# A change to a kernel

A Trainium2 kernel in raw Bass. Each change is traced through the code before it is run; then its result is given, and at the end why.

## The inputs

From the reference program:

~~~python
D_MODEL = 1024
BATCH = 1
SEQ = 256
DEPTH = 2
N_MEM = 256
N_MIXERS = 2
D_MIX = D_MODEL
XA_HEADS = 4
XA_HEAD_DIM = D_MODEL // 16
D_XA = XA_HEADS * XA_HEAD_DIM
D_TOK = D_MIX - D_XA
CONV_WIDTH = 3
ML_HEADS = 4
ML_HEAD_DIM = D_TOK // ML_HEADS
ML_CHUNK = 64
QK_CONV_WIDTH = 4
D_FF = 256 * int(math.ceil(8 * D_MODEL / 3 / 256))
LN_EPS = 1e-5
DEEPNORM_ALPHA = (2.0 * DEPTH) ** 0.25
DEEPNORM_BETA = (8.0 * DEPTH) ** -0.25
N_CONV_LAYERS = (DEPTH + 1) // 2
N_MLSTM_LAYERS = DEPTH // 2
D_IN_CONV = 3 * D_TOK + D_XA
D_IN_MLSTM = 4 * D_TOK + 2 * ML_HEADS + D_XA
DEPTH_2 = 1
CHUNK = 64
MAX_STREAM_CHUNKS = 64
POOL_WINDOWS = (2, 4, 8, 16)
POOL_GROUPS = len(POOL_WINDOWS)
D_POOL = D_MODEL // 2
POOL_GW = D_POOL // POOL_GROUPS
D_CONV = D_MODEL // 2
CONV_WIDTH_2 = 31
N_HEADS = 8
QK_NOPE = 64
QK_ROPE = 32
V_HEAD = 64
Q_LORA = 384
KV_LORA = 256
ROPE_THETA = 10000.0
Q_BLOCK = 128
N_BRANCH = 3
OFF_CONV = D_POOL
OFF_Q = OFF_CONV + 2 * D_CONV
N_EXPERTS = 16
def setup_inputs(seed=0):
    out = dict(first_inputs(seed))
    for name, value in second_inputs(seed + 1).items():
        if name != "x":
            out[name + "_2"] = value
    return out
def setup_inputs(seed=0):
    import zlib
    import numpy as np
    out = dict(_drawn_inputs(seed))
    spreads = {}
    factors = {'head_norm_g': 4.162,
     'b_gate_2': 2.727,
     'conv_b_2': 3.393,
     'conv_ln_g_2': 3.398,
     'conv_ln_b_2': 8.0,
     'q_norm_g_2': 8.0,
     'kv_norm_g_2': 4.369,
     'ln2_b_2': 2.796,
     'pool_scale_2': 5.841}
    for name, (base, spread) in spreads.items():
        noise = np.random.default_rng([zlib.crc32(name.encode()), seed]).standard_normal(out[name].shape)
        drawn = base * np.exp(spread * noise) if base else spread * noise
        out[name] = jnp.asarray(drawn.astype(out[name].dtype))
    for name, factor in factors.items():
        out[name] = (out[name] * factor).astype(out[name].dtype)
    return out
~~~

## The kernel

This version passes the check below. Parts that the changes do not touch are left out, as marked.

~~~python
import collections
import math
from contextlib import ExitStack
import numpy as np
import concourse.bass as bass
from concourse import mybir
from concourse.alu_op_type import AluOpType as ALU
D = 1024
T = 256
FF = 2816
NEXP = 16
NG = 4
# ... lines 13 to 48 left out
            tiles.append(("w_in_conv", (0,), 0, 8, n, n + 256))
    mixed(0)
    first_ffn(0, 1)
    memory(1, 0)
    first_ffn(1, 0)
    memory(1, 1)
    tiles.append(("w_gates", (), 0, 8, 0, 36))
    tiles.append(("w_in_mlstm", (0,), 0, 8, 3080, 3336))
    rows("w_in_mlstm", (0,), 8, 1536, 2304)
    for j in range(3):
        for part in range(2):
            n = 768 * part + 256 * j
            tiles.append(("w_in_mlstm", (0,), 0, 8, n, n + 256))
    rows("w_in_mlstm", (0,), 8, 2304, 3072)
    mixed(1)
    first_ffn(1, 1)
    rows("w_in_2", (0,), 8, 1536, 2208)
    for j in range(2):
        for part in range(2):
            n = 512 + 512 * part + 256 * j
            tiles.append(("w_in_2", (0,), 0, 8, n, n + 256))
    rows("w_in_2", (0,), 8, 0, 512, 4)
    tiles.append(("w_uq_2", (0,), 0, 3, 0, 512))
    tiles.append(("w_uq_2", (0,), 0, 3, 512, 768))
    tiles.append(("w_ukv_2", (0,), 0, 2, 0, D))
    def gates(b):
        for j in range(4):
            n = 2208 + 1024 * b + 256 * j
            tiles.append(("w_in_2", (0,), 0, 8, n, n + 256))
    def proj(name):
        for j in range(2):
            tiles.append((name, (0,), 0, 4, 512 * j, 512 * j + 512))
    gates(0)
    proj("pool_proj_2")
    gates(1)
    gates(2)
    proj("mla_proj_2")
    proj("conv_proj_2")
    rows("w_out_2", (0,), 8, 0, D)
    tiles.append(("ple_proj_2", (0,), 0, 2, 0, D))
    return tiles
def tile_width(t):
    return (t[3] - t[2]) * (t[5] - t[4])
PARAMS = [("conv_w", 18), ("qkconv", 48), ("conv_dw", 124), ("conv_b", 4), ("conv_g", 4), ("conv_lb", 4),
          ("b_gate", 24), ("pool_scale", 4), ("q_g", 3), ("kv_g", 2), ("pool_w", 512),
          ("ident", 128), ("mask", 384), ("invf", 16), ("b_gates", 1)]
POFF = {}
_o = 0
for _n, _w in PARAMS:
    POFF[_n] = (_o, _o + _w)
    _o += _w
NPAR = _o
ROWS = 8 + 16 + 768
NR, NS, LOOK, OPEN = 4, 4, 2, 0
CHUNKS = FF // 256
AR = 10500
FIXED = 4
RANKED = NEXP - FIXED
HALVES = [[(0, 64, q), (64, 128, q + 1)] for q in (0, 2, 5, 7, 9)]
PIECES = HALVES + [[(32 * i, 32 * i + 32, 4) for i in range(3)] + [(96, 128, 11)], [(32 * i, 32 * i + 32, 12 + i) for i in range(4)]]
ROOM = 4 * [64] + [96] + 6 * [64] + 5 * [32]
JOBS, PASSES = len(PIECES), 4
WSLOTS = 15
LATE = (2 * 512, 3 * 512, 4 * 512)
ONCE = (0, 8, 12, 17)
EROWS = 768
def halved(v, n, j):
    return (v, n, j) == (0, JOBS - 1, 5)
def job_columns(n):
    return sorted({q for _, _, q in PIECES[n]})
def group_jobs(G):
    return range(2 * G - 1, 2 * G + 1) if G else range(1)
def group_of(n):
    return (n + 1) // 2
def group_at(n):
    return 128 * ((n - 1) % 2) if n else 0
GROUPS = JOBS // 2 + 1
def spans(n):
    out = {}
    for p0, p1, q in PIECES[n]:
# ... lines 129 to 135 stand in the diff
        if n < JOBS:
            order.extend((n, q, j) for j in js for q in job_columns(n))
    def gate(*cs):
        order.extend(("gate", 0, c) for c in cs if gated)
    gate(0)
    parts(0, 0, 1, 2, 3, 4, 5)
    parts(1, 0, 1, 2, 3)
    for n in range(2, JOBS + 1):
        parts(n, 0, 1)
        parts(n - 1, 4, 5)
        if n in GATE_AT:
            gate(GATE_AT[n])
        parts(n, 2, 3)
    return order
class Signal:
    def __init__(self, sem, step=1):
        self.sem, self.step, self.value, self.after, self.dry = sem, step, 0, {}, True
    def up(self, *events):
        self.value += self.step
        for event in events:
            self.after[event] = self.value
        return self.sem, self.step
    def at(self, *event):
        return self.sem, self.after.get(event, self.step) if self.dry else self.after[event]
    def now(self):
        return self.sem, max(self.value, self.step)
    def mark(self, *event):
        self.after[event] = self.value
    def knows(self, *event):
        return event in self.after
Pass = collections.namedtuple("Pass", "pe act dve whi_made wlo_made")
class Need:
    def __init__(self, e):
        self.e, self.met = e, {}
    def wait_ge(self, sem, value):
        if self.met.get(id(sem), 0) < value:
            self.e.wait_ge(sem, value)
            self.met[id(sem)] = value
class Counting:
    def __getattr__(self, name):
        return lambda *a, **k: self
    def __enter__(self):
        return self
    def __exit__(self, *a):
        return False
class Stream:
    def __init__(self, prepare, end):
        self.prepare, self.taken, self.made, self.end = prepare, 0, 0, end
    def upto(self, i):
        while self.made <= min(i, self.end - 1):
            self.prepare(self.made)
            self.made += 1
    def tile(self, look=LOOK):
        self.upto(self.taken + look)
        self.taken += 1
    def ahead(self, look=LOOK):
        self.upto(self.taken + look - 1)
    def rows(self, ntile, hook={}, tail=False, opened=False):
        for group in row_groups(ntile, tail, opened):
            if not (opened and group[0] == 0):
                for i in range(len(group)):
                    self.tile(LOOK + len(group) - 1 - i)
            for j in group:
                if j in hook:
                    hook[j]()
def row_groups(ntile, tail, opened):
    groups = [[j] for j in range(ntile)]
    if opened:
        groups = [[0, 1]] + groups[2:]
    if tail:
        groups = groups[:-2] + [[ntile - 2, ntile - 1]]
    return groups
def blocks(ap, n):
    return ap.rearrange("p (b n) -> p b n", n=n)
def flat3(z):
    return z.rearrange("p b n -> p (b n)")
EARLY = (("ffn_w_gate", (0, 0), 0, 8, 0, 256), ("ffn_w_up", (0, 0), 0, 8, 0, 256))
def part_cuts(t):
    kb = t[3] - t[2]
    if t in EARLY:
# ... lines 216 to 224 left out
def program(nc, A, out):
# ... lines 226 to 229 left out
    with ctx:
# ... lines 231 to 460 left out
        def tensor(e):
# ... lines 462 to 480 left out
            def claim(b, *key):
                if b in holder:
                    need.wait_ge(*emptied(holder[b]))
                holder[b] = key
                place[key] = bank_t[b]
                return bank_t[b]
            def bank(*key):
                st["bank"] += 1
                return claim((st["bank"] - 1) % 4, *key)
# ... lines 490 to 557 left out
            def big_rows(tag, name, ntile, hi, lo, wait, splits=((0, 512), (512, 1024)), n0=None, hook={}, tail=False, amid=(), first_amid=(),
                         opened=None, turns={}):
                y = opened["y"] if opened else [claim(4 + j, "y", tag, j) for j in range(2)]
                outs = [[(y[i][:, 0:c1 - c0], c0, c1) for i, (c0, c1) in enumerate(splits)], None]
                for group in row_groups(ntile, tail, opened):
                    begun = opened and group[0] == 0
                    ws = opened["w"] if begun else [Tile(name, n0) for _ in group]
                    for t in range(1 if begun else 0, 2):
                        if (group[0], t) in turns:
                            turns[group[0], t]()
                        if outs[t] is None:
                            y = [claim(6 + j, "y", tag, 2 + j) for j in range(2)]
# ... lines 570 to 595 left out
            def ffn(f, n, opened=None):
# ... lines 597 to 604 left out
                for c in range(CHUNKS):
# ... lines 606 to 614 left out
                    if 0 < c < CHUNKS - 1:
                        w, d = Tile("ffn_w_down"), pend.pop(0)
                        y = y or [claim(4 + j, "y", ("ffn", f), j) for j in range(4)]
# ... lines 618 to 661 left out
            def values(l, pair):
                b = claim(4, "mixedT", l) if pair == 0 else place["mixedT", l]
# ... lines 664 to 681 left out
            def mlstm_mixer():
# ... lines 683 to 694 left out
                def weights(i):
                    b = claim(5 + i, "decay", i)
# ... lines 697 to 768 left out
            latents = {"w": [Tile("w_in_2"), Tile("w_in_2")], "y": [claim(4 + j, "y", "latent", j) for j in range(2)]}
# ... lines 770 to 778 left out
            def latents_turned():
                for n, blks in enumerate(LATENT_BANKS):
                    b = claim((4, 6, 5)[n], "latentT", n)
# ... lines 782 to 813 left out
            y = [claim(4 + j, "y", "uq", j) for j in range(4)]
# ... lines 815 to 845 left out
                    pool_groups()
            project("pool_proj_2", mhi[:, 0:4, :], mlo[:, 0:4, :], lambda k: need.wait_ge(*dve.at("poolT", 3)),
                    [claim(4 + j, "y", "pool", j) for j in range(4)])
            def turn_qk(h):
                b = bank("qkT", h)
                need.wait_ge(*dve.at("rope"))
                need.wait_ge(*act.at("kf", 1))
                for n, src in enumerate((qf, kf)):
                    for t in range(2):
                        ins = tr(b[0:96, 256 * n + 128 * t:256 * n + 128 * t + 128], src[:, t, h, :], 128)
                ins.then_inc(*pe.up(("bank", ("qkT", h))))
            def scores(h):
                i = h % 2
                b = claim(6 + i, "scores", h)
                need.wait_ge(*act.at("qkT", h))
                mm(b[:, 0:128], qkT[i][:, 0, 0:128], qkT[i][:, 1, 0:128], True, True)
                ins = mm(b[:, 128:384], qkT[i][:, 0, 128:256], qkT[i][:, 1, :], True, True)
                ins.then_inc(*pe.up(("bank", ("scores", h))))
            def turn_p(h):
                b = bank("pT", h)
                need.wait_ge(*act.at("S", h))
                for n in range(3):
                    ins = tr(b[:, 128 * n:128 * n + 128], S[h % 3][:, 128 * n:128 * n + 128], 128)
                ins.then_inc(*pe.up(("bank", ("pT", h))))
            def values(h):
                p = pTb[h % 2]
                if h == 0:
                    for t in range(2):
                        claim(4 + t, "heads", t)
                o = [place["heads", t] for t in range(2)]
                need.wait_ge(*act.at("pT", h))
                mm(o[0][:, 64 * h:64 * h + 64], p[:, 0:128], va_s[:, 0, h, :], True, True)
                mm(o[1][:, 64 * h:64 * h + 64], p[:, 128:256], va_s[:, 0, h, :], True, False)
                mm(o[1][:, 64 * h:64 * h + 64], p[:, 256:384], va_s[:, 1, h, :], False, True).then_inc(*pe.up(("values", h)))
            for step in range(12):
                for back, stage in ((4, values), (3, turn_p), (1, scores), (0, turn_qk)):
                    if 0 <= step - back < 8:
                        stage(step - back)
                gate_half()
            gate_half()
            b = bank("mean")
            need.wait_ge(*pool.at("ones"))
            for k in range(4):
                need.wait_ge(*dve.at("tap", k, 30))
                ins = mm(b[:, 0:256], ones, ca[:, k, :], k == 0, k == 3)
            ins.then_inc(*pe.up(("bank", ("mean",))))
            gate_half()
            gate_half()
            for q in range(2):
                b = bank("headsT", q)
                need.wait_ge(*dve.at("empty", ("heads", 1)))
                for k in range(2):
                    for t in range(2):
                        ins = tr(b[:, 256 * k + 128 * t:256 * k + 128 * t + 128], ob_s[:, t, 128 * (2 * q + k):128 * (2 * q + k) + 128], 128)
                ins.then_inc(*pe.up(("bank", ("headsT", q))))
            b = bank("var")
            need.wait_ge(*act.at("sq"))
            for t in range(2):
                for k in range(4):
                    ins = mm(b[:, t:t + 1], sq[:, k, 128 * t:128 * t + 128], ones[:, 0:1], k == 0, k == 3)
            ins.then_inc(*pe.up(("bank", ("var",))))
            gate_half()
            b = bank("rstd")
            need.wait_ge(*dve.at("dg"))
            mm(b[:, 0:256], ones, dg, True, True).then_inc(*pe.up(("bank", ("rstd",))))
            assert gate["n"] == 24
            project("mla_proj_2", mhi[:, 0:4, :], mlo[:, 0:4, :], lambda k: need.wait_ge(*dve.at("headsT", 1)),
                    [claim(4 + j, "y", "mla", j) for j in range(4)])
            project("conv_proj_2", mhi[:, 4:8, :], mlo[:, 4:8, :], lambda k: need.wait_ge(*dve.at("convT")),
                    [bank("convp", j) for j in range(4)])
            big_rows("out2", "w_out_2", 4, mhi, mlo, lambda j, k: need.wait_ge(*dve.at("merged", j)), tail=True)
            def affinities(t):
                if t == 0:
                    claim(4, "router")
                b = place["router",]
                need.wait_ge(*router_in.at("router"))
                for k in range(8):
                    need.wait_ge(*act.at("xT7", t, k // 4))
                    ins = mm(b[:, 16 * t:16 * t + 16], xT7[:, k, 128 * t:128 * t + 128], wr[:, k, :], k == 0, k == 7)
                if t:
                    ins.then_inc(*pe.up(("bank", ("router",))))
            def gate_part(c, t, at=None, step=None):
                if t == 0:
                    claim((7, 4, 6, 4)[c], "pleg", c)
                b = place["pleg", c]
                i = enumber[0]["gate", 0, c]
                need.wait_ge(*slot_in[i_slot(0, i)].at("we", 0, i))
                w = blocks(wslots[i_slot(0, i)], T)
                for k in range(8):
                    if k == at:
                        step()
                    ins = mm(b[:, 256 * t:256 * t + 256], xT7[:, k, 128 * t:128 * t + 128], w[:, k, :], k == 0, k == 7)
                if t:
                    ins.then_inc(*pe.up(("bank", ("pleg", c)), ("used", 0, "gate", c)))
            turned(7, 0)
            w = Tile("ple_proj_2")
            def embedded(t, n):
                b = bank("ple", t, n)
                rows_of(w, t, hhi[:, 0, :, :], hlo[:, 0, :, :], 0, [(b[:, :], 512 * n, 512 * n + 512)], True, True,
                        lambda k: need.wait_ge(*dve.at("pT")), [[("bank", ("ple", t, n))] + ([w.used()] if t and n else [])])
            embedded(0, 0)
            embedded(0, 1)
            affinities(0)
            turned(7, 1)
            embedded(1, 0)
            affinities(1)
            embedded(1, 1)
            def placing():
                b = bank("places")
                need.wait_ge(*dve.at("chosen"))
                need.wait_ge(*pool.at("earlier"))
                mm(b[:, 0:16], earlier, oh1[:, 0, :], True, True)
                mm(b[:, 16:32], earlier, oh1[:, 1, :], True, False)
                mm(b[:, 16:32], allone, oh1[:, 0, :], False, True)
                mm(b[:, 32:48], allone, oh1[:, 0, :], True, False)
                mm(b[:, 32:48], allone, oh1[:, 1, :], False, True).then_inc(*pe.up(("bank", ("places",))))
            def spread():
                b = bank("placesT")
                need.wait_ge(*dve.at("columns"))
                for t in range(2):
                    ins = tr(b[0:16, 128 * t:128 * t + 128], posq[:, t, :], 128)
                ins.then_inc(*pe.up(("bank", ("placesT",))))
            gate_part(0, 0)
            gate_part(0, 1, 2, placing)
            def experts(v, s):
                def job(n):
                    return JOBS * v + n
                def weights_in(n, q, j, width=D):
                    i = enumber[v][n, q, j]
                    need.wait_ge(*slot_in[i_slot(v, i)].at("we", v, i))
                    return blocks(wslots[i_slot(v, i)], width)
                def gather(G):
                    need.wait_ge(*s.dve.at("pick", v, G))
                    for t in range(2):
                        need.wait_ge(*dve.at("token", t))
                    w_ = 128 * len(group_jobs(G))
                    for q in range(4):
                        b = bank("gather", v, G, q)
                        for k in range(2):
                            c = 128 * (2 * q + k)
                            for z, src in enumerate((tok_hi, tok_lo)):
                                for t in range(2):
                                    ins = mm(b[:, 256 * k:256 * k + w_], src[:, t, c:c + 128], gsel[:, t, 0:w_], z == 0 and t == 0,
                                             z == 1 and t == 1)
                        ins.then_inc(*s.pe.up(("bank", ("gather", v, G, q))))
                def weighted(G):
                    b = bank("weights", v, G)
                    need.wait_ge(*dve.at("columns"))
                    for i, n in enumerate(group_jobs(G)):
                        c = group_at(n)
                        for p0, p1, q in PIECES[n]:
                            for t in range(2):
                                ins = mm(b[p0:p1, i:i + 1], gsel[:, t, c + p0:c + p1].bitcast(f32), wgtq[:, t, q:q + 1], t == 0, t == 1)
                    ins.then_inc(*s.pe.up(("bank", ("weights", v, G)), ("picked", v, G)))
                def up(n, j):
                    if j == 0:
                        claim(4 + 2 * (n % 2), "egate", v, n)
                        claim(5 + 2 * (n % 2), "eup", v, n)
                    out = [place["egate", v, n], place["eup", v, n]]
                    c0 = group_at(n)
                    ws = [(p0, p1, weights_in(n, q, j)) for p0, p1, q in PIECES[n]]
                    need.wait_ge(*s.act.at("gx", v, group_of(n), j))
                    for k in (2 * j, 2 * j + 1):
                        for z in range(2):
                            for p0, p1, w in ws:
                                ins = mm(out[z][p0:p1, :], xes[group_of(n) % 2][:, k, c0 + p0:c0 + p1], w[:, k % 2, 512 * z:512 * z + 512], k == 0, k == 7)
                    ins.then_inc(*s.pe.up(("used", v, n, j), *([("up", v, n)] if j == 3 else [])))
# ... lines 1013 to 1044 left out
                def scatter_last(n, i):
                    for t in range(2):
                        claim(4 + 2 * t + i, "back", v, n, i, t)
# ... lines 1048 to 1078 left out
                for n in range(2, JOBS + 1):
# ... lines 1080 to 1094 left out
                    if n in GATE_AT:
                        gate(GATE_AT[n])
# ... lines 1097 to 1113 left out
        def scalar(e):
# ... lines 1115 to 1502 left out
            def gate_part(c):
                need.wait_ge(*pe.at("bank", ("pleg", c)))
                if c:
                    need.wait_ge(*dve.at("opened", c - 1))
                e.activation(pg, blocks(place["pleg", c][:, :], T), ACT.Sigmoid).then_inc(*act.up(took(("pleg", c)), ("pg", c)))
# ... lines 1508 to 1518 left out
            def experts(v, s):
# ... lines 1520 to 1554 left out
                for n in range(2, JOBS + 1):
# ... lines 1556 to 1562 left out
                    if n in GATE_AT:
                        gate(GATE_AT[n])
# ... lines 1565 to 1588 left out
        def vector(e):
# ... lines 1590 to 2140 left out
            def experts(v, s, part=range(JOBS + 1), amid=None):
# ... lines 2142 to 2181 left out
                def add(n, i):
                    if n == JOBS - 1 and v in (0, PASSES - 1):
                        return
                    for t in range(2):
# ... lines 2186 to 2194 left out
                        if v == 0 and n == max(GATE_AT):
# ... lines 2196 to 2211 left out
                def enriched():
                    for t in range(2 if v == 0 else 0):
                        for c in range(GATES):
                            need.wait_ge(*dve.at("opened", c))
                        for i in range(2):
                            need.wait_ge(*dve.at("added", t, 0, max(GATE_AT) - 1, i))
# ... lines 2218 to 2244 left out
                for n in part:
# ... lines 2246 to 2258 left out
                    if n in GATE_AT:
                        gate(GATE_AT[n])
# ... lines 2261 to 2264 left out
                    if n == max(GATE_AT):
# ... lines 2266 to 2623 left out
~~~

## The check

Each version is built for the chip and then run in the instruction-level simulator with its race detector on. The run must end, and the outputs must be finite and agree with the reference within bounds. A version can fail by a data race, a semaphore race, a deadlock, NaN or inf, wrong values, a read of memory that it has not written, or a refusal by the build. The simulator fills memory that was never written with NaN and refuses most reads of bytes that still belong to an earlier tile. The race detector takes semaphore waits and drains, with what follows from them, as order. Queue order serves between TensorE's matmuls and transposes, except in the row-tile case below; on another engine it does not order a compute instruction's write after an earlier compute instruction's read, whatever the distance. It also counts as data races, when nothing orders them, two engines on one PSUM bank and 32-partition quadrant, reads included; two matmuls from different row tiles of one tiling mode into one bank and quadrant; and two Pool instructions in which different Q7 cores both read or both write the same 16 partitions, the cores being counted from each operand's start partition. A wait on an engine's compute instruction covers its earlier compute instructions. Most reads of SBUF or PSUM bytes last written under another tensor's name are refused, padding included.

## Change 1, to the kernel above

~~~diff
--- before.py
+++ after.py
@@ -129,7 +129,7 @@
         out[q] = (min(p0, out.get(q, (p0, p1))[0]), p1)
     return [(p0, p1, q) for q, (p0, p1) in sorted(out.items())]
 GATES = 4
-GATE_AT = {3: 1, 4: 2, 5: 3}
+GATE_AT = {4: 1, 5: 2, 6: 3}
 def expert_tiles(gated):
     order = []
     def parts(n, *js):
~~~

### Trace

1. The diff has one hunk: `GATE_AT = {3: 1, 4: 2, 5: 3}` becomes `{4: 1, 5: 2, 6: 3}`. It moves gate columns c = 1, 2, 3 one job later. It touches the tile order in `expert_tiles`, the `n in GATE_AT` branches on TensorE, ScalarE and VectorE, the PSUM banks of `("pleg", c)`, and `max(GATE_AT)`, which goes from 5 to 6. No shapes or sizes change.

2. Loop range. `HALVES` has 5 entries and `PIECES` adds 2, so `JOBS` = 7 and `range(2, JOBS + 1)` gives n = 2..7. Keys 4, 5 and 6 are all visited, so all three gates are still issued. With c = 0 issued outside the loop, `GATES` = 4 agrees. No gate is dropped.

3. Weight slots. `gate(GATE_AT[n])` in `expert_tiles` adds `("gate", 0, c)` after `parts(n, 0, 1)` and `parts(n - 1, 4, 5)`, and before `parts(n, 2, 3)`. The consumer takes its index from `enumber[0]["gate", 0, c]`, presumably numbered from the same order. The table and the consumers therefore shift together, and this gives no fault by itself.

4. PSUM banks. `gate_part` does `claim((7, 4, 6, 4)[c], "pleg", c)`, so c = 1 takes bank 4, c = 2 bank 6 and c = 3 bank 4. `up(n, 0)` does `claim(4 + 2 * (n % 2), "egate", v, n)` and `claim(5 + 2 * (n % 2), "eup", v, n)`. Even n holds banks 4 and 5; odd n holds 6 and 7.
Before: at n = 3 job 3 held 6, 7 and the gate took 4; at n = 4 job 4 held 4, 5 and the gate took 6; at n = 5 job 5 held 6, 7 and the gate took 4. The gate always took a bank of the previous job's parity.
After: at n = 4 the gate takes 4, job 4's own `egate`; at n = 5 it takes 6, job 5's `egate`; at n = 6 it takes 4, job 6's `egate`. All three meet the bank of the current job.

5. Is job 4's group open at that moment? The TensorE lines 1080 to 1094 just before `if n in GATE_AT:` are left out. The tile order places `(4, q, 0)` and `(4, q, 1)` before the gate and `(4, q, 2)`, `(4, q, 3)` after it, and TensorE takes weights through that same numbering. On that order `up(4, 0)` and `up(4, 1)` come first, covering k = 0..3 of 8, with the start at `k == 0` and the stop only at `k == 7`. The accumulation is half done when the gate arrives.

6. What does the claim do? `if b in holder: need.wait_ge(*emptied(holder[b]))`. At n = 4, `holder[4]` is `("egate", 0, 4)`, set by `up(4, 0)`. TensorE then waits until that bank has been emptied. The reader that empties it must wait for the completed product, and `("up", v, n)` is signalled only by `if j == 3`, that is by `up(4, 3)`. That instruction stands behind the gate in TensorE's own stream. TensorE waits for a reader that waits for a later TensorE instruction.

7. Could the wait be satisfied early? `Signal.at` gives a default only while `dry`; in the real pass it returns `self.after[event]`, the value after the emptying of job 4, not of job 2. `Need.wait_ge` skips only values already waited for, and no earlier wait can have reached that one. The body of `emptied` is left out, but a weaker wait would not rescue the result: the gate's `k == 0` start clears the bank's written bits and overwrites the columns it writes, as the Trainium skill says of PSUM, so job 4's partial sums would be lost. The suspicion stands.

8. `max(GATE_AT)` = 6 on VectorE. `enriched` now waits for `("added", t, 0, 5, i)`; `add(5, i)` is not skipped, so that event can exist. The branch `if v == 0 and n == max(GATE_AT)` now wants n = 6, but `add` returns first for `n == JOBS - 1` = 6 at v = 0, so the branch is never reached. What it does is left out; a lost wait or update there would be a second fault, met later.

9. ScalarE's `gate_part(c)` waits for `pe.at("bank", ("pleg", c))` and for `opened` of c - 1. Column 0 is issued before the loop on TensorE and is untouched. Column 1's bank event never comes, so ScalarE would stall there as well if it reached it.

10. Ranking. The claim of bank 4 at n = 4 in the first pass is a cycle within TensorE's own stream, on every schedule that keeps the printed tile order. The unreachable branch in `add` lies behind it. The forecast is a deadlock at gate column 1, with TensorE waiting for job 4's `egate` to be emptied before `up(4, 2)` and `up(4, 3)` have been issued.

Verdict before the run: it deadlocks (chance of passing: 3 in 100).

### Result

The version deadlocked.

~~~text
DeadlockException: Deadlock detected!
simulate(): machine quiescent with 8 timeline(s) still parked — deadlock:
  Core 0: ACT waits for PE, PE waits for ACT.
  The program has branches, so an instruction said to be still to come may never run.
  Core 0: ACT is stuck at I-5092 (EventSemaphore, just before kernel.py:1507): s_pe (Sem100) is 519 and must be >= 520. PE I-17773 (Matmult, kernel.py:466) would add 1, but comes 16 instructions after I-17757, where PE is stuck; 40 more instructions would add to it.
  Core 0: PE is stuck at I-17757 (EventSemaphore, just before kernel.py:466): s_act (Sem101) is 612 and must be >= 614. ACT I-5093 (Activation, kernel.py:1507) would add 1, but comes 2 instructions after I-5092, where ACT is stuck; 18 more instructions would add to it.
  Core 0: DVE is stuck at I-8359 (TensorTensor, kernel.py:2211): s_act (Sem101) is 612 and must be >= 613. ACT I-5093 (Activation, kernel.py:1507) would add 1, but comes 2 instructions after I-5092, where ACT is stuck; 18 more instructions would add to it.
  Core 0: PL is stuck at I-9257 (TensorTensor, kernel.py:2325): s_dve (Sem102) is 912 and must be >= 949. DVE I-8359 (TensorTensor, kernel.py:2211) would add 1, but DVE is stuck at it; 59 more instructions would add to it.
  Core 0: SP is stuck at I-20805 (FusedRegOps, just before kernel.py:2472): s_pe (Sem100) is 519 and must be >= 520. PE I-17773 (Matmult, kernel.py:466) would add 1, but comes 16 instructions after I-17757, where PE is stuck; 40 more instructions would add to it.
~~~

## Trying a fix

Step 6 found it: PE's s_act >= 614 is the `egate` bank claim at `n` = 4, but ACT stands before its gate activation (613), needing s_pe 520, set by the last of the gate's sixteen matmuls. Gates now need the previous job's banks: 6, 4, 6.

~~~diff
--- before.py
+++ after.py
@@ -927,5 +927,5 @@
             def gate_part(c, t, at=None, step=None):
                 if t == 0:
-                    claim((7, 4, 6, 4)[c], "pleg", c)
+                    claim((7, 6, 4, 6)[c], "pleg", c)
                 b = place["pleg", c]
                 i = enumber[0]["gate", 0, c]
~~~

At `n` = 4, 5 and 6 the gate takes the first bank of job 3, 4 and 5, whose emptying does not depend on the gate. That restores the old parity, and later claims follow `holder`. The main risk is the branch on `max(GATE_AT)` in `add`: with 6 it is never reached, because job 6 returns early at `v` = 0. If it held the wait for `enriched`, a race or a missing sum may now show. The odds are about even. Chance of passing: 48 in 100.

The patched version passed the check.

The run confirms that moving the gate banks removes the deadlock and leaves the check clean; the patched version was not run on a chip. The patch cures the fault and keeps the new `GATE_AT`, giving up none of it. The try states the `egate` claim at `n` = 4 as fact; that is likely, as the first gate that meets the current job's bank, but the message prints neither column nor job, and the body of `emptied` is left out. The try also states as fact that the branch on `max(GATE_AT)` stands in `add` and is never reached; lines between the two are left out. Swapping the job parity in `up` would be another place to mend, untested and wider.

## Why change 1 failed

The rule comes from the code and the message: a gate may not claim a bank whose emptying its reader performs only after reading that gate. Before the change, gates at n = 3, 4, 5 on banks 4, 6, 4 met jobs 2, 3, 4, already past. A chip would hang too: the Trainium skill names unsatisfiable semaphore waits as a cause of hangs.

The trace in hindsight. The forecast was right. Steps 4 and 6 decided it: the gate claims the current job's bank and waits for its emptying.

Step 8's suspected second fault, "so the branch is never reached", concerns lines that the patched version keeps, with `max(GATE_AT)` still 6. It caused no failure there; whether the branch stands inside `add`, what it does, and why missing it, if it is missed, is harmless stay open, as lines around it are left out.

Step 10's "a cycle within TensorE's own stream" is false: the message shows ACT waiting for PE and PE for ACT. Step 9's "if it reached it" is settled as far as the message goes: ScalarE stands before the activation of a gate column, at line 1507.

Steps 5, 6 and 10 rest on left-out TensorE lines for placing `up(4, 2)` and `up(4, 3)` after the gate; the reported cycle does not need that.

To carry over. When work is moved to another step of a loop whose PSUM banks alternate by step parity, recompute which holder its claim meets, and check that the holder's emptying depends neither on the moved work nor on anything queued behind it. Where one engine both empties the holder and reads the moved work, the emptying must come first in its queue.
